# A change to a kernel

A Trainium2 kernel in Tile. Each change is traced through the code before it is run; then its result is given, and at the end why.

## The inputs

From the reference program:

~~~python
D_MODEL = 1024
BATCH = 1
SEQ = 1024
DEPTH = 1
D_MIX = D_MODEL
MLA_HEADS = 4
MLA_NOPE = 128
MLA_ROPE = 64
MLA_V = 128
MLA_WIDTH = MLA_HEADS * MLA_V
Q_LORA = 256
KV_LORA = 128
ROPE_THETA = 10000.0
Q_BLOCK = 128
RW_HEAD = 64
RW_WIDTH = D_MIX - MLA_WIDTH
RW_HEADS = RW_WIDTH // RW_HEAD
W_LORA = 64
A_LORA = 64
RW_GN_EPS = 64e-5
NORM_EPS = 1e-6
MLA_COLS = Q_LORA + KV_LORA + MLA_ROPE
RW_SHIFT_COLS = 3 * RW_WIDTH + W_LORA + A_LORA
GATE_COLS = D_MIX
D_IN = MLA_COLS + RW_SHIFT_COLS + GATE_COLS
kernel_name = 'hymba_mla_rwkv7_sandwich'
_first_inputs = setup_inputs
_narrow_inputs = setup_inputs
~~~

The reference program's inputs, by name, type and shape:

~~~text
x: float32 [1, 1024, 1024]
positions: int32 [1, 1024]
norm_pre_g: float32 [1, 1024]
w_in: float32 [1, 1024, 3136]
mla_q_norm_g: float32 [1, 256]
mla_w_uq: float32 [1, 256, 768]
mla_kv_norm_g: float32 [1, 128]
mla_w_ukv: float32 [1, 128, 1024]
rw_mu: float32 [1, 1664]
rw_w0: float32 [1, 512]
rw_w2: float32 [1, 64, 512]
rw_a0: float32 [1, 512]
rw_a2: float32 [1, 64, 512]
rw_k_k: float32 [1, 512]
rw_k_a: float32 [1, 512]
rw_r_k: float32 [1, 8, 64]
rw_ln_g: float32 [1, 512]
rw_ln_b: float32 [1, 512]
w_out: float32 [1, 1024, 1024]
norm_post_g: float32 [1, 1024]
~~~

## The kernel

This version passes the check below.

~~~python
import math
import concourse.bass as bass
import concourse.tile as tile
from concourse import mybir
F32 = mybir.dt.float32
F32R = mybir.dt.float32r
BF16 = mybir.dt.bfloat16
I32 = mybir.dt.int32
AF = mybir.ActivationFunctionType
ALU = mybir.AluOpType
AX = mybir.AxisListType
PSUM = bass.MemoryType.PSUM
DRAM = bass.MemoryType.DRAM
T = 1024
D = 1024
HALF = 512
CH = 64
NCH = HALF // CH
CO_R, CO_K, CO_V, CO_X, CO_Z = 448, 960, 1472, 1984, 2112
EPS = 1e-6
GN_EPS = 64e-5
LAM = math.exp(-0.5)
SCALE = 192 ** -0.5
V_MU_R, V_MU_K, V_MU_V, V_MU_X = 0, 4, 8, 12
V_W0, V_A0, V_KK, V_KA, V_RK, V_LG, V_LB = 13, 17, 21, 25, 29, 33, 37
V_PRE, V_QG, V_KVG = 41, 49, 51
NV = 52
C_ID, C_MA, C_CA, C_BO, C_CE, C_SC, C_IF = 0, 128, 256, 384, 512, 640, 1160
NC_ = 1192
TWO_PI_PARTS = (6.28125, 0.001934051513671875, 1.2552365660667419e-06, 1.5893254712295857e-08)
def hymba_layer(tc, x, pos, w_in, w_out, w_uq, w_ukv, vecs, w2, a2, consts, post_g, out, dbg=None):
    nc = tc.nc
    V, S, G, PE, SP = nc.vector, nc.scalar, nc.gpsimd, nc.tensor, nc.sync
    uid = [0]
    def alloc(pool, shape, tag, dt=F32, bufs=None):
        uid[0] += 1
        kw = {} if bufs is None else {"bufs": bufs}
        return pool.tile(list(shape), dt, tag=tag, name=f"{tag}_{uid[0]}", **kw)
    def bc(ap, shape):
        return ap.to_broadcast(list(shape))
    with tc.tile_pool(name="cst", bufs=1) as cp, \
            tc.tile_pool(name="dr", bufs=1, space=DRAM) as dp:
        cst = alloc(cp, (128, NC_), "cst")
        vec = alloc(cp, (128, NV), "vec")
        SP.dma_start(cst, consts)
        SP.dma_start(vec, vecs)
        ident = cst[:, C_ID:C_ID + 128]
        maskA = cst[:, C_MA:C_MA + 128]
        causal = cst[:, C_CA:C_CA + 128]
        bones = cst[:, C_BO:C_BO + 128]
        center = cst[:, C_CE:C_CE + 128]
        scmask = cst[:, C_SC:C_SC + 520]
        invf = cst[:, C_IF:C_IF + 32]
        epst = alloc(cp, (128, 2), "epst")
        V.memset(epst[:, 0:1], EPS)
        V.memset(epst[:, 1:2], GN_EPS)
        omm = alloc(cp, (128, 13), "omm")
        V.tensor_scalar(omm, vec[:, 0:13], -1.0, 1.0, ALU.mult, ALU.add)
        oka = alloc(cp, (128, 4), "oka")
        V.tensor_scalar(oka, vec[:, V_KA:V_KA + 4], -1.0, 1.0, ALU.mult, ALU.add)
        nkk = alloc(cp, (128, 4), "nkk")
        V.tensor_scalar(nkk, vec[:, V_KK:V_KK + 4], -1.0, 0.0, ALU.mult, ALU.add)
        plast = alloc(cp, (128, 13), "plast")
        V.memset(plast, 0.0)
        Sst = alloc(cp, (128, 4, 64), "Sst")
        V.memset(Sst, 0.0)
        zs = alloc(dp, (D, T), "zs")
        yrw = alloc(dp, (HALF, T), "yrw")
        cTd = alloc(dp, (2, 128, 3, HALF), "cTd")
        krd = alloc(dp, (2, 128, 4, 64), "krd")
        phase1(tc, locals())
        phase2(tc, locals())
        if dbg:
            for k_, v_ in dbg.items():
                SP.dma_start(v_, locals()[k_])
def phase1(tc, E):
    nc = tc.nc
    V, S, G, PE, SP = nc.vector, nc.scalar, nc.gpsimd, nc.tensor, nc.sync
    alloc, bc = E["alloc"], E["bc"]
    vec, omm, oka, nkk, plast, Sst = (E[k] for k in ("vec", "omm", "oka", "nkk", "plast", "Sst"))
    ident, maskA, bones, center, scmask = (E[k] for k in ("ident", "maskA", "bones", "center", "scmask"))
    epst, x, w_in, w2, a2 = (E[k] for k in ("epst", "x", "w_in", "w2", "a2"))
    zs, yrw, cTd, krd, dp = (E[k] for k in ("zs", "yrw", "cTd", "krd", "dp"))
    with tc.tile_pool(name="p1", bufs=1) as P1, \
            tc.tile_pool(name="p1ps", bufs=2, space=PSUM) as PP:
        def pj(shape=(128, 512)):
            return alloc(PP, shape, "pj", bufs=4)
        def wk(shape=(128, 512)):
            return alloc(PP, shape, "wk", bufs=2)
        def chp(shape=(128, 512)):
            return alloc(PP, shape, "ch", bufs=2)
        def col(c):
            return vec[:, c:c + 1]
        lora = {}
        for nm, src in (("w", w2), ("a", a2)):
            wf = alloc(P1, (128, 512), "wf", bufs=3)
            SP.dma_start(wf[0:64], src)
            SP.dma_start(wf[64:128], src)
            wh = alloc(P1, (128, 512), f"l{nm}h", F32R)
            wl = alloc(P1, (128, 512), f"l{nm}l", F32R)
            G.tensor_scalar(wh, wf, 1.0, 1.0, ALU.mult, ALU.mult)
            G.tensor_tensor(wl, wf, wh.bitcast(F32), ALU.subtract)
            lora[nm] = (wh, wl)
        def stage_a(h):
            uH = alloc(P1, (128, 8, HALF), "uH", F32R)
            uL = alloc(P1, (128, 8, HALF), "uL", F32R)
            for pr in range(2):
                xs = []
                for q in range(2):
                    t = h * 4 + pr * 2 + q
                    xt = alloc(P1, (128, D), "wf", bufs=3)
                    SP.dma_start(xt, x[t * 128:(t + 1) * 128, :])
                    junk = alloc(P1, (128, D), "junk", BF16)
                    ss = alloc(P1, (128, 1), "ss1", bufs=4)
                    S.activation(junk, xt, AF.Square, accum_out=ss)
                    sd = alloc(P1, (128, 1), "sd1", bufs=4)
                    S.activation(sd, ss, AF.Sqrt, bias=epst[:, 0:1], scale=1.0 / D)
                    rs = alloc(P1, (128, 1), "rs1", bufs=4)
                    V.reciprocal(rs, sd)
                    V.tensor_scalar_mul(xt, xt, rs)
                    xs.append(xt)
                for k2 in range(4):
                    ps = wk((128, 2, 256))
                    for kk in range(2):
                        kb = k2 * 2 + kk
                        for q in range(2):
                            PE.transpose(ps[:, kk, q * 128:(q + 1) * 128], xs[q][:, kb * 128:(kb + 1) * 128], ident)
                    for kk in range(2):
                        kb = k2 * 2 + kk
                        sl = slice(pr * 256, pr * 256 + 256)
                        S.activation(uH[:, kb, sl], ps[:, kk], AF.Copy, scale=col(V_PRE + kb))
                        V.scalar_tensor_tensor(uL[:, kb, sl], ps[:, kk], col(V_PRE + kb),
                                               uH[:, kb, sl].bitcast(F32), ALU.mult, ALU.subtract)
            return uH, uL
        def load_w(src, shape):
            wf = alloc(P1, shape, "wf", bufs=3)
            SP.dma_start(wf, src)
            wh = alloc(P1, shape, "wh", F32R, bufs=2)
            wl = alloc(P1, shape, "wl", F32R, bufs=2)
            G.tensor_scalar(wh, wf, 1.0, 1.0, ALU.mult, ALU.mult)
            G.tensor_tensor(wl, wf, wh.bitcast(F32), ALU.subtract)
            return wh, wl
        def proj(u, c0):
            uH, uL = u
            wh, wl = load_w(w_in[:, c0:c0 + 128].rearrange("(k p) n -> p k n", p=128), (128, 8, 128))
            ps = pj()
            n = 0
            for kb in range(8):
                for w_, u_ in ((wh, uH), (wh, uL), (wl, uH)):
                    PE.matmul(ps, w_[:, kb], u_[:, kb], start=(n == 0), stop=(n == 23))
                    n += 1
            return ps
        def shifted(ps, vi, tag, bufs):
            q = alloc(P1, (128, 512), "q", bufs=2)
            S.activation(q, ps, AF.Copy, scale=omm[:, vi:vi + 1])
            o = alloc(P1, (128, 512), tag, bufs=bufs)
            V.scalar_tensor_tensor(o[:, 1:512], ps[:, 0:511], col(vi), q[:, 1:512], ALU.mult, ALU.add)
            V.scalar_tensor_tensor(o[:, 0:1], plast[:, vi:vi + 1], col(vi), q[:, 0:1], ALU.mult, ALU.add)
            S.copy(plast[:, vi:vi + 1], ps[:, 511:512])
            return o
        def lora_in(h, u):
            px = shifted(proj(u, CO_X), V_MU_X, "px", 1)
            th = alloc(P1, (128, 512), "th")
            S.activation(th[0:64], px[0:64], AF.Tanh)
            xw = alloc(P1, (128, 512), "xw", F32R)
            xa = alloc(P1, (128, 512), "xa", F32R)
            V.tensor_copy(xw[0:64], th[0:64])
            V.tensor_tensor(xw[64:128], th[0:64], xw[0:64].bitcast(F32), ALU.subtract)
            V.tensor_copy(xa[64:128], px[64:128])
            V.tensor_tensor(xa[0:64], px[64:128], xa[64:128].bitcast(F32), ALU.subtract)
            return xw, xa
        def lora_mm(nm, xx, cb):
            wh, wl = lora[nm]
            ps = pj()
            PE.matmul(ps, wh[:, cb * 128:(cb + 1) * 128], xx, start=True, stop=False)
            PE.matmul(ps, wl[:, cb * 128:(cb + 1) * 128], xx, start=False, stop=True)
            return ps
        def group_tiles():
            return dict(
                LS=alloc(P1, (128, NCH, 2, 2, 128), "LS"),
                SV=alloc(P1, (128, NCH, 2, 2, 64), "SV"),
                BK=alloc(P1, (128, NCH, 2, 2, 64), "BK"),
                AB=alloc(P1, (128, NCH, 2, 128), "AB"),
                Dg=alloc(P1, (128, 2, NCH), "Dg", bufs=2),
                bv=[None, None],
            )
        def prep(h, u, xx, g, cl, gt):
            cb = 2 * g + cl
            LS, SV, BK, AB, Dg = (gt[k] for k in ("LS", "SV", "BK", "AB", "Dg"))
            xw, xa = xx
            pw = lora_mm("w", xw, cb)
            sg = alloc(P1, (128, NCH, 65), "sg")
            G.memset(sg[:, :, 0:1], 0.0)
            S.activation(sg[:, :, 1:65], pw.rearrange("p (c t) -> p c t", t=64), AF.Sigmoid, bias=col(V_W0 + cb))
            pa = lora_mm("a", xa, cb)
            a = alloc(P1, (128, 512), "a")
            S.activation(a, pa, AF.Sigmoid, bias=col(V_A0 + cb))
            cs = alloc(P1, (128, NCH, 65), "cs")
            V.tensor_tensor_scan(cs.rearrange("p c t -> p (c t)"), scmask, sg.rearrange("p c t -> p (c t)"),
                                 0.0, ALU.mult, ALU.add)
            Ed = alloc(P1, (128, NCH, 65), "Ed")
            S.activation(Ed, cs, AF.Exp, scale=-LAM)
            Ei = alloc(P1, (128, NCH, 64), "Ei")
            S.activation(Ei, cs[:, :, 1:65], AF.Exp, scale=LAM)
            V.tensor_copy(Dg[:, cl], Ed[:, :, 64])
            k = shifted(proj(u, CO_K + cb * 128), V_MU_K + cb, "k", 1)
            sq = alloc(P1, (128, 512), "sq")
            S.activation(sq, k, AF.Square, scale=col(V_KK + cb))
            pss = wk((128, 512))
            for c in range(NCH):
                for e in range(2):
                    r = slice(e * 64, e * 64 + 64)
                    PE.matmul(pss[r, c:c + 1], sq[r, c * 64:(c + 1) * 64], bones[r, e * 64:e * 64 + 1],
                              start=True, stop=True)
            rn = alloc(P1, (128, NCH), "rn", bufs=2)
            V.tensor_scalar_max(rn, pss[:, 0:NCH], 1e-24)
            V.reciprocal(rn, rn)
            rs = alloc(P1, (128, NCH, 2), "rs", bufs=2)
            G.memset(rs, 1.0)
            G.tensor_copy(rs[0:64, :, 0], rn[0:64])
            G.tensor_copy(rs[64:128, :, 1], rn[64:128])
            kf = alloc(P1, (128, 512), "kf")
            G.tensor_scalar(kf, a, col(V_KA + cb), oka[:, cb:cb + 1], ALU.mult, ALU.add)
            V.tensor_tensor(kf, k, kf, ALU.mult)
            aE = a
            V.tensor_tensor(aE, a, Ei.rearrange("p c t -> p (c t)"), ALU.mult)
            pl = alloc(P1, (128, NCH, 3, 64), "pl")
            k3 = k.rearrange("p (c t) -> p c t", t=64)
            V.scalar_tensor_tensor(pl[:, :, 1], k3, nkk[:, cb:cb + 1], aE.rearrange("p (c t) -> p c t", t=64),
                                   ALU.mult, ALU.mult)
            kf3 = kf.rearrange("p (c t) -> p c t", t=64)
            V.tensor_tensor(pl[0:64, :, 2], kf3[0:64], Ei[0:64], ALU.mult)
            V.tensor_tensor(pl[64:128, :, 0], kf3[64:128], Ei[64:128], ALU.mult)
            for e in range(2):
                r = slice(e * 64, e * 64 + 64)
                V.scalar_tensor_tensor(LS[r, :, cl, e, 0:64], k3[r], vec[r, V_KK + cb:V_KK + cb + 1], Ed[r, :, 0:64],
                                       ALU.mult, ALU.mult)
            rr = shifted(proj(u, CO_R + cb * 128), V_MU_R + cb, "r", 1)
            r3 = rr.rearrange("p (c t) -> p c t", t=64)
            for e in range(2):
                r = slice(e * 64, e * 64 + 64)
                V.tensor_tensor(LS[r, :, cl, e, 64:128], r3[r], Ed[r, :, 1:65], ALU.mult)
            rk = alloc(P1, (128, 512), "sq")
            V.scalar_tensor_tensor(rk, rr, col(V_RK + cb), kf, ALU.mult, ALU.mult)
            v = shifted(proj(u, CO_V + cb * 128), V_MU_V + cb, "v", 1)
            pb = pj()
            PE.matmul(pb, bones, rk, start=True, stop=True)
            bv = alloc(P1, (128, 512), "bv", bufs=3)
            V.tensor_tensor(bv, pb, v, ALU.mult)
            gt["bv"][cl] = bv
            pv = wk((128, 4, 128))
            for w_ in range(4):
                PE.transpose(pv[:, w_], v[:, w_ * 128:(w_ + 1) * 128], ident)
            S.copy(SV[64:128, 0::2, cl, 0, :], pv[0:64, :, 0:64])
            V.tensor_copy(SV[64:128, 1::2, cl, 0, :], pv[64:128, :, 0:64])
            S.copy(SV[0:64, 0::2, cl, 1, :], pv[0:64, :, 64:128])
            V.tensor_copy(SV[0:64, 1::2, cl, 1, :], pv[64:128, :, 64:128])
            for c4 in range(0, NCH, 4):
                pX = wk((128, 4, 128))
                pY = wk((128, 4, 128))
                for ci in range(4):
                    c = c4 + ci
                    for e in range(2):
                        r = slice(e * 64, e * 64 + 64)
                        o = slice(64 - e * 64, 128 - e * 64)
                        PE.matmul(pX[r, ci], pl[r, c, 1], LS[r, c, cl, e, :], start=True, stop=True)
                        PE.matmul(pY[o, ci], pl[r, c, 2 - 2 * e], LS[r, c, cl, e, :], start=True, stop=True)
                for ci in range(4):
                    c = c4 + ci
                    V.scalar_tensor_tensor(AB[:, c, cl], pX[:, ci], rn[:, c:c + 1], maskA, ALU.mult, ALU.mult)
                for e in range(2):
                    o = slice(64 - e * 64, 128 - e * 64)
                    V.tensor_tensor(LS[o, c4:c4 + 4, cl, e, :], pY[o],
                                    bc(maskA[o].unsqueeze(1), (64, 4, 128)), ALU.mult)
            for e in range(2):
                r = slice(e * 64, e * 64 + 64)
                pB = wk((128, NCH, 64))
                for c in range(NCH):
                    PE.transpose(pB[:, c], pl[r, c, 1 - e:3 - e].rearrange("p a b -> p (a b)"), ident[r, r])
                V.tensor_tensor(BK[:, :, cl, e], pB, bc(rs[:, :, e:e + 1], (128, NCH, 64)), ALU.mult)
        TT = alloc(P1, (128, NCH, 2, 64), "TT")
        G.memset(TT, 0.0)
        def inverse(h, g, gt):
            AB = gt["AB"]
            sa = alloc(E["dp"], (2, 2, NCH, 2, 32, 32), f"sa{h}{g}")
            sx = alloc(E["dp"], (2, NCH, 2, 32, 32), f"sx{h}{g}")
            st = alloc(E["dp"], (2, 2, NCH, 2, 32, 32), f"st{h}{g}")
            for e in range(2):
                for b in range(2):
                    p0 = e * 64 + b * 32
                    SP.dma_start(sa[e, b].rearrange("c l j t -> j (c l) t"),
                                 AB[p0:p0 + 32, :, :, b * 32:b * 32 + 32].rearrange("p c l t -> p (c l) t"))
            At = alloc(P1, (64, 32, 32), "At")
            SP.dma_start(At, sa.rearrange("e b c l j t -> (e b c l) j t"))
            X = alloc(P1, (64, 32, 32), "X")
            Xf = X.rearrange("p i c -> p (i c)")
            G.memset(X, 0.0)
            G.memset(Xf[:, 0::33], 1.0)
            for j in range(31):
                n, w = 31 - j, j + 1
                tmp = alloc(P1, (64, 256), "tmp", bufs=2)
                t3 = tmp[:, 0:n * w].rearrange("p (n w) -> p n w", w=w)
                V.tensor_tensor(t3, bc(At[:, j, j + 1:32].unsqueeze(2), (64, n, w)),
                                bc(X[:, j, 0:w].unsqueeze(1), (64, n, w)), ALU.mult)
                V.tensor_tensor(X[:, j + 1:32, 0:w], X[:, j + 1:32, 0:w], t3, ALU.add)
            Xt = alloc(P1, (64, 32, 32), "Xt")
            V.tensor_copy(Xt, X.rearrange("p i c -> p c i"))
            for e in range(2):
                SP.dma_start(sx[e].rearrange("c l i j -> (c l) i j"), X[e * 32:e * 32 + 16])
            SP.dma_start(st.rearrange("e b c l j t -> (e b c l) j t"), Xt)
            X1 = alloc(P1, (128, NCH, 2, 32), "X1")
            X2T = alloc(P1, (128, NCH, 32), "X2T")
            for e in range(2):
                p0 = e * 64
                SP.dma_start(X1[p0:p0 + 32].rearrange("p c l j -> p (c l) j"), sx[e].rearrange("c l i j -> i (c l) j"))
                for b in range(2):
                    SP.dma_start(TT[p0 + b * 32:p0 + b * 32 + 32, :, :, b * 32:b * 32 + 32].rearrange("p c l t -> p (c l) t"),
                                 st[e, b].rearrange("c l j t -> j (c l) t"))
                for cl in range(2):
                    q = cl * 2 + e
                    SP.dma_start(X2T[q * 32:q * 32 + 32], st[e, 1, :, cl].rearrange("c j t -> j c t"))
            pF = chp((128, NCH, 32))
            for c in range(NCH):
                for cl in range(2):
                    for e in range(2):
                        q = cl * 2 + e
                        r = slice(e * 64, e * 64 + 32)
                        PE.matmul(pF[q * 32:q * 32 + 32, c], AB[r, c, cl, 32:64], X1[r, c, cl], start=True, stop=True)
            F = alloc(P1, (128, NCH, 32), "F")
            V.tensor_copy(F, pF)
            for cl in range(2):
                pG = chp((128, NCH, 32))
                for c in range(NCH):
                    for e in range(2):
                        q = slice((cl * 2 + e) * 32, (cl * 2 + e) * 32 + 32)
                        r = slice(e * 64, e * 64 + 32)
                        PE.matmul(pG[r, c], F[q, c], X2T[q, c], start=True, stop=True)
                V.tensor_copy(TT[0:32, :, cl, 32:64], pG[0:32])
                S.copy(TT[64:96, :, cl, 32:64], pG[64:96])
        def chain(h, g, gt):
            LS, SV, BK, AB, Dg = (gt[k] for k in ("LS", "SV", "BK", "AB", "Dg"))
            YT = alloc(P1, (128, 2, HALF), "YT")
            ev = (slice(0, 64), slice(64, 128))
            G.tensor_copy(SV[0:64, 0, :, 0, :], Sst[0:64, 2 * g:2 * g + 2])
            G.tensor_copy(SV[64:128, 0, :, 1, :], Sst[64:128, 2 * g:2 * g + 2])
            for c in range(NCH):
                pR = chp((128, 2, 64))
                for cl in range(2):
                    for e in range(2):
                        PE.matmul(pR[ev[e], cl], LS[:, c, cl, e, 0:64], SV[:, c, cl, e], start=True, stop=True)
                Rs = alloc(P1, (128, 2, 64), "Rs", bufs=2)
                V.tensor_copy(Rs, pR)
                SD = alloc(P1, (128, 2, 64), "SD", bufs=2)
                for e in range(2):
                    G.tensor_tensor(SD[ev[e]], SV[ev[e], c, :, e, :], bc(Dg[ev[e], :, c:c + 1], (64, 2, 64)), ALU.mult)
                pU = chp((128, 2, 64))
                for cl in range(2):
                    for e in range(2):
                        PE.matmul(pU[ev[e], cl], TT[ev[e], c, cl], Rs[ev[e], cl], start=True, stop=True)
                pY = chp((128, 2, 64))
                for cl in range(2):
                    for e in range(2):
                        PE.matmul(pY[ev[e], cl], SV[:, c, cl, e], LS[:, c, cl, e, 64:128], start=(cl == 0), stop=False,
                                  skip_group_check=True)
                S.copy(SV[0:64, c, :, 0, :], pU[0:64])
                V.tensor_copy(SV[64:128, c, :, 1, :], pU[64:128])
                pS = chp((128, 2, 64))
                for cl in range(2):
                    for e in range(2):
                        PE.matmul(pS[ev[e], cl], BK[:, c, cl, e], SV[:, c, cl, e], start=True, stop=True)
                for cl in range(2):
                    for e in range(2):
                        PE.matmul(pY[ev[e], cl], SV[ev[e], c, cl, e], AB[ev[e], c, cl, 64:128], start=False, stop=True,
                                  skip_group_check=True)
                for e in range(2):
                    for cl in range(2):
                        dst = SV[ev[e], c + 1, cl, e, :] if c + 1 < NCH else Sst[ev[e], 2 * g + cl]
                        V.scalar_tensor_tensor(dst, pS[ev[e], cl], Dg[ev[e], cl, c:c + 1], SD[ev[e], cl],
                                               ALU.mult, ALU.add)
                S.copy(YT[:, :, c * 64:(c + 1) * 64], pY)
            for cl in range(2):
                cb = 2 * g + cl
                pc = chp()
                PE.matmul(pc, center, YT[:, cl], start=True, stop=True)
                ysq = alloc(P1, (128, 512), "ysq")
                S.activation(ysq, pc, AF.Square)
                pvv = chp()
                PE.matmul(pvv, bones, ysq, start=True, stop=True)
                rstd = alloc(P1, (128, 512), "rstd")
                S.activation(rstd, pvv, AF.Ln, bias=epst[:, 1:2], scale=1.0 / 64)
                S.activation(rstd, rstd, AF.Exp, scale=-0.5)
                yn = alloc(P1, (128, 512), "ysq")
                V.tensor_tensor(yn, pc, rstd, ALU.mult)
                V.scalar_tensor_tensor(yn, yn, col(V_LG + cb), gt["bv"][cl], ALU.mult, ALU.add)
                SP.dma_start(yrw[cb * 128:(cb + 1) * 128, h * HALF:(h + 1) * HALF], yn)
        def mla_in(h, u):
            uH, uL = u
            pss = [pj((128, 448)) for _ in range(4)]
            for k2 in range(4):
                wh, wl = load_w(w_in[k2 * 256:(k2 + 1) * 256, 0:448].rearrange("(k p) n -> p k n", p=128), (128, 2, 448))
                for t in range(4):
                    tk = slice(t * 128, (t + 1) * 128)
                    for kk in range(2):
                        kb = k2 * 2 + kk
                        PE.matmul(pss[t], uH[:, kb, tk], wh[:, kk], start=(kb == 0), stop=False, skip_group_check=True)
                        PE.matmul(pss[t], uH[:, kb, tk], wl[:, kk], start=False, stop=False, skip_group_check=True)
                        PE.matmul(pss[t], uL[:, kb, tk], wh[:, kk], start=False, stop=(kb == 7), skip_group_check=True)
            ss = alloc(P1, (128, 2, 4), "mss")
            cq = alloc(P1, (128, 4, 384), "cq")
            kr = alloc(P1, (128, 4, 64), "kr")
            for t in range(4):
                V.tensor_copy(cq[:, t], pss[t][:, 0:384])
                S.copy(kr[:, t], pss[t][:, 384:448])
                junk = alloc(P1, (128, 1024), "junk", BF16)
                S.activation(junk[:, 0:256], cq[:, t, 0:256], AF.Square, accum_out=ss[:, 0, t:t + 1])
                S.activation(junk[:, 256:384], cq[:, t, 256:384], AF.Square, accum_out=ss[:, 1, t:t + 1])
            SP.dma_start(krd[h], kr)
            S.activation(ss[:, 0], ss[:, 0], AF.Sqrt, bias=epst[:, 0:1], scale=1.0 / 256)
            S.activation(ss[:, 1], ss[:, 1], AF.Sqrt, bias=epst[:, 0:1], scale=1.0 / 128)
            V.reciprocal(ss, ss)
            for t in range(4):
                V.tensor_scalar_mul(cq[:, t, 0:256], cq[:, t, 0:256], ss[:, 0, t:t + 1])
                V.tensor_scalar_mul(cq[:, t, 256:384], cq[:, t, 256:384], ss[:, 1, t:t + 1])
            for b in range(3):
                ps = wk()
                for t in range(4):
                    PE.transpose(ps[:, t * 128:(t + 1) * 128], cq[:, t, b * 128:(b + 1) * 128], ident)
                cT = alloc(P1, (128, 512), "cT")
                S.activation(cT, ps, AF.Copy, scale=col(V_QG + b))
                SP.dma_start(cTd[h, :, b], cT)
        def zgate(h, u):
            for b in range(8):
                ps = proj(u, CO_Z + b * 128)
                zt = alloc(P1, (128, 512), "zt", bufs=2)
                S.activation(zt, ps, AF.Silu)
                SP.dma_start(zs[b * 128:(b + 1) * 128, h * HALF:(h + 1) * HALF], zt)
        for h in range(2):
            u = stage_a(h)
            xx = lora_in(h, u)
            for g in range(2):
                gt = group_tiles()
                for cl in range(2):
                    prep(h, u, xx, g, cl, gt)
                inverse(h, g, gt)
                chain(h, g, gt)
                if g == 0:
                    mla_in(h, u)
                else:
                    zgate(h, u)
def phase2(tc, E):
    nc = tc.nc
    V, S, G, PE, SP = nc.vector, nc.scalar, nc.gpsimd, nc.tensor, nc.sync
    alloc, bc = E["alloc"], E["bc"]
    vec, epst, ident, causal, invf = (E[k] for k in ("vec", "epst", "ident", "causal", "invf"))
    x, pos, w_out, w_uq, w_ukv, post_g, out = (E[k] for k in ("x", "pos", "w_out", "w_uq", "w_ukv", "post_g", "out"))
    zs, yrw, cTd, krd = (E[k] for k in ("zs", "yrw", "cTd", "krd"))
    with tc.tile_pool(name="pw", bufs=1) as PW, \
            tc.tile_pool(name="p2ps", bufs=2, space=PSUM) as PP:
        yT = alloc(PW, (128, 4, T), "yT")
        woH = alloc(PW, (128, 8, D), "woH", F32R)
        woL = alloc(PW, (128, 8, D), "woL", F32R)
        def ps_s():
            return alloc(PP, (128, 1024), "ss", bufs=2)
        def wk(shape=(128, 512)):
            return alloc(PP, shape, "wk", bufs=2)
        def acc(shape=(128, 512)):
            return alloc(PP, shape, "acc", bufs=2)
        def split(dst_h, dst_l, src, eng_h=None, eng_l=None):
            if eng_h is S:
                S.copy(dst_h, src)
            else:
                G.tensor_scalar(dst_h, src, 1.0, 1.0, ALU.mult, ALU.mult)
            (eng_l or V).tensor_tensor(dst_l, src, dst_h.bitcast(F32), ALU.subtract)
        with tc.tile_pool(name="pa", bufs=1) as PA:
            cqH = alloc(PA, (128, 2, T), "cqH", F32R)
            cqL = alloc(PA, (128, 2, T), "cqL", F32R)
            ckH = alloc(PA, (128, T), "ckH", F32R)
            ckL = alloc(PA, (128, T), "ckL", F32R)
            uqH = alloc(PA, (128, 2, 768), "uqH", F32R)
            uqL = alloc(PA, (128, 2, 768), "uqL", F32R)
            ukH = alloc(PA, (128, 1024), "ukH", F32R)
            ukL = alloc(PA, (128, 1024), "ukL", F32R)
            krT = alloc(PA, (128, 2, T), "krT", F32R)
            qrT = alloc(PA, (128, 4, T), "qrT", F32R)
            with tc.tile_pool(name="ps", bufs=1) as P2:
                posi = alloc(P2, (128, 8), "posi", I32)
                SP.dma_start(posi, pos)
                posf = alloc(P2, (128, 8), "posf")
                V.tensor_copy(posf, posi)
                sh = (128, 8, 32)
                ang = alloc(P2, sh, "ang")
                for t in range(8):
                    V.tensor_scalar_mul(ang[:, t], invf, posf[:, t:t + 1])
                kq = alloc(P2, sh, "kq")
                MAGIC = 12582912.0
                V.tensor_scalar_mul(kq, ang, 1.0 / (2 * math.pi))
                V.tensor_scalar_add(kq, kq, MAGIC)
                V.tensor_scalar_add(kq, kq, -MAGIC)
                for part in TWO_PI_PARTS:
                    V.scalar_tensor_tensor(ang, kq, -part, ang, ALU.mult, ALU.add)
                sint = alloc(P2, sh, "sint")
                cost = alloc(P2, sh, "cost")
                def wrap(dst, src, off):
                    V.tensor_scalar_add(dst, src, off)
                    V.tensor_scalar(kq, dst, math.pi, -2 * math.pi, ALU.is_gt, ALU.mult)
                    V.tensor_tensor(dst, dst, kq, ALU.add)
                    V.tensor_scalar(kq, dst, -math.pi, 2 * math.pi, ALU.is_lt, ALU.mult)
                    V.tensor_tensor(dst, dst, kq, ALU.add)
                    V.tensor_scalar(dst, dst, 3.1415925, -3.1415925, ALU.min, ALU.max)
                    S.activation(dst, dst, AF.Sin)
                wrap(sint, ang, 0.0)
                wrap(cost, ang, math.pi / 2)
                for h in range(2):
                    ct = alloc(P2, (128, 3, HALF), "ct", bufs=1)
                    SP.dma_start(ct, cTd[h])
                    sl = slice(h * HALF, (h + 1) * HALF)
                    split(cqH[:, :, sl], cqL[:, :, sl], ct[:, 0:2], S)
                    split(ckH[:, sl], ckL[:, sl], ct[:, 2], S)
                wf = alloc(P2, (128, 2, 768), "wf", bufs=2)
                SP.dma_start(wf, w_uq.rearrange("(k p) n -> p k n", p=128))
                split(uqH, uqL, wf)
                wf = alloc(P2, (128, 1024), "wf", bufs=2)
                SP.dma_start(wf, w_ukv)
                split(ukH, ukL, wf)
                krt = alloc(P2, (128, 8, 64), "krt")
                for h in range(2):
                    SP.dma_start(krt[:, h * 4:h * 4 + 4], krd[h])
                def rope(dst, src, nh, cs, sn):
                    t1 = alloc(P2, (128, 256), "rt1")
                    t2 = alloc(P2, (128, 256), "rt2")
                    n = 1
                    for s_ in src[..., 0:32].shape[1:]:
                        n *= s_
                    shp = list(src.shape[1:-1]) + [32]
                    a1 = t1[:, 0:n].rearrange("p (a b) -> p a b", b=32)
                    a2_ = t2[:, 0:n].rearrange("p (a b) -> p a b", b=32)
                    V.tensor_tensor(a1, src[:, :, 0:32], cs, ALU.mult)
                    V.tensor_tensor(a2_, src[:, :, 32:64], sn, ALU.mult)
                    V.tensor_tensor(dst[:, :, 0:32], a1, a2_, ALU.subtract)
                    t3 = alloc(P2, (128, 256), "rt1")
                    t4 = alloc(P2, (128, 256), "rt2")
                    a3 = t3[:, 0:n].rearrange("p (a b) -> p a b", b=32)
                    a4 = t4[:, 0:n].rearrange("p (a b) -> p a b", b=32)
                    V.tensor_tensor(a3, src[:, :, 32:64], cs, ALU.mult)
                    V.tensor_tensor(a4, src[:, :, 0:32], sn, ALU.mult)
                    V.tensor_tensor(dst[:, :, 32:64], a3, a4, ALU.add)
                kro = alloc(P2, (128, 8, 64), "kro")
                rope(kro, krt, 8, cost, sint)
                kst = alloc(P2, (128, 2, 8, 2, 64), "kst")
                krr = alloc(P2, (128, 8, 64), "krr", F32R)
                S.copy(krr, kro)
                for d_ in range(2):
                    G.tensor_scalar(kst[:, 0, :, d_], krr.bitcast(F32), 1.0, 1.0, ALU.mult, ALU.mult)
                    V.tensor_tensor(kst[:, 1, :, d_], kro, krr.bitcast(F32), ALU.subtract)
                for p_ in range(2):
                    for t4 in range(2):
                        ps = wk()
                        for t in range(4):
                            PE.transpose(ps[:, t * 128:(t + 1) * 128],
                                         kst[:, p_, t4 * 4 + t].rearrange("p d c -> p (d c)"), ident)
                        S.copy(krT[:, p_, t4 * 512:(t4 + 1) * 512], ps)
                uqr_h = uqH.rearrange("p k (h c) -> p k h c", c=192)
                uqr_l = uqL.rearrange("p k (h c) -> p k h c", c=192)
                for t in range(8):
                    tk = slice(t * 128, (t + 1) * 128)
                    ps = acc((128, 4, 64))
                    n = 0
                    for kb in range(2):
                        for l_, r_ in ((cqH, uqr_h), (cqH, uqr_l), (cqL, uqr_h)):
                            PE.matmul(ps, l_[:, kb, tk], r_[:, kb, :, 128:192], start=(n == 0), stop=(n == 5))
                            n += 1
                    qo = alloc(P2, (128, 4, 64), "qo", bufs=2)
                    rope(qo, ps, 4, bc(cost[:, t].unsqueeze(1), (128, 4, 32)), bc(sint[:, t].unsqueeze(1), (128, 4, 32)))
                    qs = alloc(P2, (128, 4, 2, 64), "qs", bufs=2)
                    qrr = alloc(P2, (128, 4, 64), "qrr", F32R, bufs=2)
                    S.copy(qrr, qo)
                    G.tensor_scalar(qs[:, :, 0], qrr.bitcast(F32), 1.0, 1.0, ALU.mult, ALU.mult)
                    V.tensor_tensor(qs[:, :, 1], qo, qrr.bitcast(F32), ALU.subtract)
                    pt = wk((128, 4, 128))
                    for hd in range(4):
                        PE.transpose(pt[:, hd], qs[:, hd].rearrange("p d c -> p (d c)"), ident)
                    S.copy(qrT[:, :, tk], pt)
            with tc.tile_pool(name="ph", bufs=1) as P2:
                def head(hd):
                    qT = alloc(P2, (128, 2, T), "qT", F32R)
                    kT = alloc(P2, (128, 2, T), "kT", F32R)
                    vt = alloc(P2, (128, 2, 8, 128), "vt", F32R)
                    c0 = hd * 192
                    for t2 in range(2):
                        sl = slice(t2 * 512, (t2 + 1) * 512)
                        ps = acc()
                        n = 0
                        for kb in range(2):
                            for l_, r_ in ((uqH, cqH), (uqH, cqL), (uqL, cqH)):
                                PE.matmul(ps, l_[:, kb, c0:c0 + 128], r_[:, kb, sl], start=(n == 0), stop=(n == 5))
                                n += 1
                        S.copy(qT[:, 0, sl], ps)
                        V.tensor_tensor(qT[:, 1, sl], ps, qT[:, 0, sl].bitcast(F32), ALU.subtract)
                        ps = acc()
                        k0 = hd * 256
                        for n, (l_, r_) in enumerate(((ukH, ckH), (ukH, ckL), (ukL, ckH))):
                            PE.matmul(ps, l_[:, k0:k0 + 128], r_[:, sl], start=(n == 0), stop=(n == 2))
                        S.copy(kT[:, 0, sl], ps)
                        V.tensor_tensor(kT[:, 1, sl], ps, kT[:, 0, sl].bitcast(F32), ALU.subtract)
                        ps = acc((128, 4, 128))
                        for t in range(4):
                            tk = slice(t2 * 512 + t * 128, t2 * 512 + (t + 1) * 128)
                            for n, (l_, r_) in enumerate(((ckH, ukH), (ckH, ukL), (ckL, ukH))):
                                PE.matmul(ps[:, t], l_[:, tk], r_[:, k0 + 128:k0 + 256], start=(n == 0), stop=(n == 2))
                        S.copy(vt[:, 0, t2 * 4:t2 * 4 + 4], ps)
                        V.tensor_tensor(vt[:, 1, t2 * 4:t2 * 4 + 4], ps, vt[:, 0, t2 * 4:t2 * 4 + 4].bitcast(F32), ALU.subtract)
                    for g in range(4):
                        PH = alloc(P2, (128, 8, 256), "PH", F32R)
                        PL = alloc(P2, (128, 8, 256), "PL", F32R)
                        for qi in range(2):
                            i = 2 * g + qi
                            e = (i + 1) * 128
                            tk = slice(i * 128, e)
                            sc = ps_s()
                            for b0 in range(0, e, 512):
                                b1 = min(e, b0 + 512)
                                ks = slice(b0, b1)
                                for n, (l_, r_) in enumerate((
                                        (qT[:, 0, tk], kT[:, 0, ks]), (qT[:, 0, tk], kT[:, 1, ks]), (qT[:, 1, tk], kT[:, 0, ks]),
                                        (qrT[:, hd, tk], krT[:, 0, ks]), (qrT[:, hd, tk], krT[:, 1, ks]))):
                                    PE.matmul(sc[:, ks], l_, r_, start=(n == 0), stop=(n == 4))
                            V.tensor_tensor(sc[:, tk], sc[:, tk], causal, ALU.add)
                            mx = alloc(P2, (128, 1), "mx", bufs=4)
                            V.reduce_max(mx, sc[:, 0:e], axis=AX.X)
                            V.tensor_scalar_mul(mx, mx, -SCALE)
                            pr = alloc(P2, (128, T), "pr", bufs=2)
                            sm = alloc(P2, (128, 1), "sm", bufs=4)
                            S.activation(pr[:, 0:e], sc[:, 0:e], AF.Exp, bias=mx, scale=SCALE, accum_out=sm)
                            V.reciprocal(sm, sm)
                            V.tensor_scalar_mul(pr[:, 0:e], pr[:, 0:e], sm)
                            for b0 in range(0, i + 1, 4):
                                nb = min(4, i + 1 - b0)
                                pt = wk((128, 4, 128))
                                for j in range(nb):
                                    PE.transpose(pt[:, j], pr[:, (b0 + j) * 128:(b0 + j + 1) * 128], ident)
                                o = slice(qi * 128, qi * 128 + 128)
                                S.copy(PH[:, b0:b0 + nb, o], pt[:, 0:nb])
                                V.tensor_tensor(PL[:, b0:b0 + nb, o], pt[:, 0:nb], PH[:, b0:b0 + nb, o].bitcast(F32), ALU.subtract)
                        py = acc((128, 256))
                        nk = 2 * g + 2
                        for j in range(nk):
                            o = slice(128, 256) if j == nk - 1 else slice(0, 256)
                            for n, (l_, r_) in enumerate(((vt[:, 0, j], PH[:, j, o]), (vt[:, 0, j], PL[:, j, o]), (vt[:, 1, j], PH[:, j, o]))):
                                PE.matmul(py[:, o], l_, r_, start=(j == 0 and n == 0), stop=(j == nk - 1 and n == 2),
                                          skip_group_check=True)
                        zt = alloc(P2, (128, 256), "zt", bufs=2)
                        tk = slice(g * 256, (g + 1) * 256)
                        SP.dma_start(zt, zs[hd * 128:(hd + 1) * 128, tk])
                        V.tensor_tensor(yT[:, hd, tk], py, zt, ALU.mult)
                for hd in range(4):
                    head(hd)
        with tc.tile_pool(name="po", bufs=1) as P2:
            for kb in range(8):
                wf = alloc(P2, (128, D), "wf", bufs=2)
                SP.dma_start(wf, w_out[kb * 128:(kb + 1) * 128, :])
                split(woH[:, kb], woL[:, kb], wf, None, G)
            pg = alloc(P2, (128, D), "pg")
            SP.dma_start(pg, post_g.partition_broadcast(128))
            for t in range(8):
                tk = slice(t * 128, (t + 1) * 128)
                xr = alloc(P2, (128, D), "xr", bufs=2)
                SP.dma_start(xr, x[tk, :])
                yw = alloc(P2, (128, 4, 128), "yw", bufs=2)
                SP.dma_start(yw, yrw[:, tk].rearrange("(c p) t -> p c t", p=128))
                zw = alloc(P2, (128, 4, 128), "zw", bufs=2)
                SP.dma_start(zw, zs[HALF:, tk].rearrange("(c p) t -> p c t", p=128))
                for cb in range(4):
                    V.scalar_tensor_tensor(yw[:, cb], yw[:, cb], vec[:, V_LB + cb:V_LB + cb + 1], zw[:, cb], ALU.add, ALU.mult)
                wH = alloc(P2, (128, 8, 128), "ywH", F32R, bufs=2)
                wL = alloc(P2, (128, 8, 128), "ywL", F32R, bufs=2)
                split(wH[:, 0:4], wL[:, 0:4], yT[:, :, tk], S, G)
                split(wH[:, 4:8], wL[:, 4:8], yw, S, G)
                po = ps_s()
                for nb in range(2):
                    ns = slice(nb * 512, (nb + 1) * 512)
                    n = 0
                    for kb in range(8):
                        for l_, r_ in ((wH, woH), (wH, woL), (wL, woH)):
                            PE.matmul(po[:, ns], l_[:, kb], r_[:, kb, ns], start=(n == 0), stop=(n == 23))
                            n += 1
                junk = alloc(P2, (128, D), "junk", BF16)
                ss = alloc(P2, (128, 1), "oss", bufs=2)
                S.activation(junk, po, AF.Square, accum_out=ss)
                S.activation(ss, ss, AF.Sqrt, bias=epst[:, 0:1], scale=1.0 / D)
                V.reciprocal(ss, ss)
                o = alloc(P2, (128, D), "o", bufs=2)
                V.scalar_tensor_tensor(o, po, ss, pg, ALU.mult, ALU.mult)
                G.tensor_tensor(o, o, xr, ALU.add)
                SP.dma_start(out[tk, :], o)
INV_FREQ = [
    1.0, 0.7498942017555237, 0.5623413324356079, 0.4216965138912201, 0.3162277638912201, 0.23713737726211548,
    0.17782793939113617, 0.1333521455526352, 0.10000000149011612, 0.0749894231557846, 0.05623413249850273,
    0.04216964915394783, 0.03162277489900589, 0.023713737726211548, 0.017782794311642647, 0.013335213996469975,
    0.009999999776482582, 0.007498942315578461, 0.005623413249850273, 0.0042169648222625256, 0.003162277629598975,
    0.0023713738191872835, 0.0017782794311642647, 0.0013335214462131262, 0.0010000000474974513, 0.0007498941849917173,
    0.000562341301701963, 0.0004216965171508491, 0.0003162277571391314, 0.00023713737027719617, 0.00017782794020604342,
    0.0001333521504420787]
def _constants():
    import numpy as np
    c = np.zeros((128, NC_), np.float32)
    p = np.arange(128)
    c[:, C_ID:C_ID + 128] = np.eye(128)
    j, t = (p % 64)[:, None], np.arange(64)[None, :]
    c[:, C_MA:C_MA + 64] = j < t
    c[:, C_MA + 64:C_MA + 128] = j <= t
    c[:, C_CA:C_CA + 128] = np.where(p[:, None] >= p[None, :], 0.0, -1e30)
    same = (p[:, None] // 64) == (p[None, :] // 64)
    c[:, C_BO:C_BO + 128] = same
    c[:, C_CE:C_CE + 128] = np.eye(128) - same / 64.0
    c[:, C_SC:C_SC + 520] = (np.arange(520) % 65 != 0)[None, :]
    c[:, C_IF:C_IF + 32] = np.array(INV_FREQ, np.float32)[None, :]
    return c
def _arrays(inputs):
    import numpy as np
    g = {k: np.asarray(v) for k, v in inputs.items()}
    def cols(v):
        return np.asarray(v).reshape(-1, 128).T
    mu = g["rw_mu"][0]
    vecs = np.concatenate([
        cols(mu[0:512]), cols(mu[512:1024]), cols(mu[1024:1536]), cols(mu[1536:1664]),
        cols(g["rw_w0"][0]), cols(g["rw_a0"][0]), cols(g["rw_k_k"][0]), cols(g["rw_k_a"][0]),
        cols(g["rw_r_k"][0]), cols(g["rw_ln_g"][0]), cols(g["rw_ln_b"][0]),
        cols(g["norm_pre_g"][0]), cols(g["mla_q_norm_g"][0]), cols(g["mla_kv_norm_g"][0])], axis=1)
    return {
        "x": g["x"][0], "pos": g["positions"].reshape(8, 128).T, "w_in": g["w_in"][0], "w_out": g["w_out"][0],
        "w_uq": g["mla_w_uq"][0], "w_ukv": g["mla_w_ukv"][0], "vecs": vecs, "w2": g["rw_w2"][0], "a2": g["rw_a2"][0],
        "consts": _constants(), "post_g": g["norm_post_g"][0],
    }
def kernel(**inputs):
    import numpy as _np
    import concourse.bacc as _bacc
    import concourse.tile as _tile
    from concourse import mybir as _mybir
    from concourse.bass_utils import run_bass_kernel_spmd as _run
    nc = _bacc.Bacc("TRN2", target_bir_lowering=False, num_devices=1)
    arrays, args = {}, []
    for name, a in _arrays(inputs).items():
        a = _np.ascontiguousarray(a)
        arrays[f"in_{name}_dram"] = a
        args.append(nc.dram_tensor(f"in_{name}_dram", a.shape, _mybir.dt.from_np(a.dtype), kind="ExternalInput").ap())
    o = nc.dram_tensor("out_0_dram", (T, D), _mybir.dt.float32, kind="ExternalOutput").ap()
    with _tile.TileContext(nc) as tc:
        hymba_layer(tc, *args, o)
    r = _run(nc, [arrays], core_ids=[0])
    return r.results[0]["out_0_dram"].reshape(1, T, D)
~~~

## The check

Each version is built for the chip and then run in the instruction-level simulator with its race detector on. The run must end, and the outputs must be finite and agree with the reference within bounds. A version can fail by a data race, a semaphore race, a deadlock, NaN or inf, wrong values, a read of memory that it has not written, or a refusal by the build. The simulator fills memory that was never written with NaN and refuses most reads of bytes that still belong to an earlier tile. Tile gives a tile its slot at its first write; tiles of one tag take their slots in the order in which the code first writes them, while other ready work may be reordered; a deadlock over slots is found when the kernel is built.

## Change 1, to the kernel above

~~~diff
--- before.py
+++ after.py
@@ -84,11 +84,11 @@
     with tc.tile_pool(name="p1", bufs=1) as P1, \
             tc.tile_pool(name="p1ps", bufs=2, space=PSUM) as PP:
         def pj(shape=(128, 512)):
-            return alloc(PP, shape, "pj", bufs=4)
+            return alloc(PP, shape, "pj", bufs=3)
         def wk(shape=(128, 512)):
             return alloc(PP, shape, "wk", bufs=2)
         def chp(shape=(128, 512)):
-            return alloc(PP, shape, "ch", bufs=2)
+            return alloc(PP, shape, "ch", bufs=3)
         def col(c):
             return vec[:, c:c + 1]
         lora = {}
@@ -348,6 +348,11 @@
                 for cl in range(2):
                     for e in range(2):
                         PE.matmul(pR[ev[e], cl], LS[:, c, cl, e, 0:64], SV[:, c, cl, e], start=True, stop=True)
+                pY = chp((128, 2, 64))
+                for cl in range(2):
+                    for e in range(2):
+                        PE.matmul(pY[ev[e], cl], SV[:, c, cl, e], LS[:, c, cl, e, 64:128], start=(cl == 0), stop=False,
+                                  skip_group_check=True)
                 Rs = alloc(P1, (128, 2, 64), "Rs", bufs=2)
                 V.tensor_copy(Rs, pR)
                 SD = alloc(P1, (128, 2, 64), "SD", bufs=2)
@@ -357,11 +362,6 @@
                 for cl in range(2):
                     for e in range(2):
                         PE.matmul(pU[ev[e], cl], TT[ev[e], c, cl], Rs[ev[e], cl], start=True, stop=True)
-                pY = chp((128, 2, 64))
-                for cl in range(2):
-                    for e in range(2):
-                        PE.matmul(pY[ev[e], cl], SV[:, c, cl, e], LS[:, c, cl, e, 64:128], start=(cl == 0), stop=False,
-                                  skip_group_check=True)
                 S.copy(SV[0:64, c, :, 0, :], pU[0:64])
                 V.tensor_copy(SV[64:128, c, :, 1, :], pU[64:128])
                 pS = chp((128, 2, 64))
@@ -395,7 +395,7 @@
                 SP.dma_start(yrw[cb * 128:(cb + 1) * 128, h * HALF:(h + 1) * HALF], yn)
         def mla_in(h, u):
             uH, uL = u
-            pss = [pj((128, 448)) for _ in range(4)]
+            pss = [pj((128, 448)) for _ in range(3)] + [wk((128, 448))]
             for k2 in range(4):
                 wh, wl = load_w(w_in[k2 * 256:(k2 + 1) * 256, 0:448].rearrange("(k p) n -> p k n", p=128), (128, 2, 448))
                 for t in range(4):
@@ -428,8 +428,8 @@
                 cT = alloc(P1, (128, 512), "cT")
                 S.activation(cT, ps, AF.Copy, scale=col(V_QG + b))
                 SP.dma_start(cTd[h, :, b], cT)
-        def zgate(h, u):
-            for b in range(8):
+        def zgate(h, u, b0, b1):
+            for b in range(b0, b1):
                 ps = proj(u, CO_Z + b * 128)
                 zt = alloc(P1, (128, 512), "zt", bufs=2)
                 S.activation(zt, ps, AF.Silu)
@@ -445,8 +445,9 @@
                 chain(h, g, gt)
                 if g == 0:
                     mla_in(h, u)
+                    zgate(h, u, 0, 3)
                 else:
-                    zgate(h, u)
+                    zgate(h, u, 3, 8)
 def phase2(tc, E):
     nc = tc.nc
     V, S, G, PE, SP = nc.vector, nc.scalar, nc.gpsimd, nc.tensor, nc.sync
~~~

### Trace

1. The diff, hunk by hunk.
 - `pj` goes from `bufs=4` to `bufs=3`; `chp` from `bufs=2` to `bufs=3` (PSUM pool `p1ps`, tags "pj" and "ch").
 - In `chain`, the allocation of `pY` and its four opening matmuls move from after the `pU` matmuls to before `Rs`.
 - In `mla_in`, `pss` becomes three "pj" tiles and one "wk" tile of shape (128, 448).
 - `zgate` takes `b0, b1` and loops `range(b0, b1)`.
 - The caller runs `zgate(h, u, 0, 3)` after `mla_in` at g == 0 and `zgate(h, u, 3, 8)` at g == 1.

2. PSUM space. Each tile is at most 128 x 512 fp32, 2 KiB per partition, one bank. Before: 4 + 2 + 2 = 8. After: 3 + 2 + 3 = 8. The Trainium skill's PSUM page gives 8 banks per partition, so phase 1 fits exactly. (128, 448) fp32 is 1792 bytes, padded to a bank. `p2ps` opens after `p1ps` closes. No space fault.

3. Do three "pj" slots suffice outside `mla_in`? `prep` holds `pw`, read by one Sigmoid; `pa`, likewise; then `proj` tiles, each released after `shifted` reads it three times; then `pb`, read by one multiply. Each is consumed before or soon after the next is written, and no consumer waits on a later "pj" tile. At most one is live by need. Closed.

4. "ch" rotation in `chain`. Order of first writes per chunk is now pR, pY, pU, pS (before pR, pU, pY, pS). With three slots, c = 0: pR slot 0, pY slot 1, pU slot 2, pS must take a freed slot. pR is freed after `V.tensor_copy(Rs, pR)`, which precedes pU in data flow. So pS takes pR's slot; its matmuls need `SV` updated from pU, which needs pU only. Next chunk: c = 1's pR needs a slot; pU is freed by its two copies, and SV for c + 1 comes from pS. pY(0) is freed by `S.copy(YT...)`, which needs the closing pY matmuls, which need `SV` after the pU copies and nothing later. No cycle: pY(1) needs a slot from pU(0), pY(0) or pS(0), all freed by work written before. Last chunk c = 7 is the same. The tail uses pc and pvv per cl: two live, three slots. `inverse` uses pF, pG, pG, one live at a time. Closed.

5. Does the moved pY read the right data? The opening matmuls read `SV[:, c, cl, e]` and `LS[:, c, cl, e, 64:128]`. In the old place they stood before `S.copy(SV[0:64, c, :, 0, :], pU[0:64])` and `V.tensor_copy(SV[64:128, c, :, 1, :], pU[64:128])`, so they saw the state half (rows 0:64 for e = 0) and the v half. In the new place they still precede both copies and follow the state write, `dst = SV[ev[e], c + 1, cl, e, :]` of the previous chunk or the G copies for c = 0. SD reads the same state and writes SD only; between new and old place nothing writes SV or LS. Same values; Tile adds the write-after-read order against the copies.

6. The accumulation bits of pY. cl = 0 matmuls have `start=True`, clearing bank x quadrants of rows ev[e]; cl = 1 has `start=False`. For e = 0: cl 0 clears rows 0:64 and sets columns 0:64; e = 1 does rows 64:128 likewise. cl = 1 at columns 64:128 finds clear bits and overwrites. The closing matmuls use `start=False` and add. Matmuls between them now also include pU's, with `start=True`. Does pU share pY's bank? pY is live until its `S.copy`, and each tile owns a whole bank, so pU clears another bank. pS likewise was already between. Finite and equal sums.

7. `mla_in` with three "pj" and a "wk". All four accumulate at once: `pss[0..2]` take all three "pj" slots, `pss[3]` one of two "wk" slots. The k2 loop calls `load_w`, which uses SBUF only, so no further "pj" or "wk" is written until the group ends. The readers `V.tensor_copy(cq[:, t], pss[t][:, 0:384])` and `S.copy(kr[:, t], ...)` free them. Then `ps = wk()` for b = 0, 1, 2 uses the other slot and then the freed one. `pss[3]` is allocated in order; first writes in "wk" order: the preceding `pB` tiles from `prep`, then pss[3] at k2 = 0, t = 3, then ps. Earlier "pj" users (`pb`) and "wk" users (`pB`) have readers written earlier. Can a "wk" or "pj" writer inside chain hold things? chain uses only "ch". No cycle. Flags: per t, kb == 0 starts, and kb == 7 stops; the bank of pss[3] is its own.

8. `zgate` split. Union over both calls per h: b = 0..2 then 3..7, 8 blocks, rows b*128 of `zs`, columns of h. All of zs is written before phase 2 reads it. `u` is still needed at g = 0: `uH, uL` have one buffer, and the next `stage_a` comes after g = 1, so they are live. Later `prep` for g = 1 also reads u. Tags: "zt" bufs=2, "wf" bufs=3, "wh"/"wl" bufs=2, "pj". The load order is wf, wh, wl per `proj`.

9. "wh"/"wl" shape: mla_in uses (128, 2, 448), zgate (128, 8, 128); both rotate by tag, sized at the max, 1024 elements, as before. Does zgate at g = 0 wait on anything of g = 1? Its `zt` store to `zs` depends only on Silu. `CO_Z + b*128` = 2112 + 896 + 128 = 3136 at b = 7, equal to D_IN = 448 + 1664 + 1024. Closed.

10. PE order and the "ch" slots against `PE` in-order issue: pY's matmuls at c now stand ahead of pU's, and need one free slot. At c = 1 pR takes the oldest-freed; live by then: pS(0) until the `dst` writes, pY(0) until `S.copy(YT...)`. pR(1) depends on the dst writes anyway; pY(1) then takes pS(0)'s or pY(0)'s slot, both released by earlier V and S work. The S copy to YT waits only for PE matmuls written before. No PE instruction waits on one behind it.

11. Bank collisions: two engines meet in a bank only within one tile or where a later tile takes a freed slot, and Tile serialises those; the moved pY has a separate bank from pR, which V reads meanwhile. Row tiles: pY's opening matmuls contract all 128 partitions, while the closing ones contract 64-row halves, `SV[ev[e], ...]` into rows ev[e] of the output. For e = 0 row tile 0 writes rows 0:64; e = 1 row tile 64 writes rows 64:128: disjoint quadrants, and unchanged in kind.

12. Weighing. Nothing found fails. The riskiest new access is the early pY group held open across pU, closed by its own bank and by SV being overwritten only after its reads; next is pss[3] in "wk", closed by no "wk" write falling inside the k2 loop. The forecast is a pass.

Verdict before the run: it passes the check (chance of passing: 94 in 100).

### Result

The version passed the check.

## Why change 1 passed

A near version deadlocked:

~~~text
DeadlockException: Deadlock detected!
Tile sg_339_1822 (needed by I-1823, InstMemset from kernel.py::193) is waiting for a slot of tag 'sg' of pool 'p1' (bufs=1); all of that tag's slots are held by sg_298_1572.
Tile wh_259_1345 (needed by I-1347, InstTensorScalarPtr from kernel.py::140) is waiting for a slot of tag 'wh' of pool 'p1' (bufs=2); all of that tag's slots are held by wh_253_1285, wh_256_1315.
Tile wf_282_1496 (needed by I-1497, InstDMACopy from kernel.py::137) is waiting for a slot of tag 'wf' of pool 'p1' (bufs=3); all of that tag's slots are held by wf_258_1343, wf_261_1373, wf_277_1462.
[cut]
~~~

From that version to this one:

~~~diff
--- before.py
+++ after.py
@@ -396,5 +396,5 @@
         def mla_in(h, u):
             uH, uL = u
-            pss = [pj((128, 448)) for _ in range(4)]
+            pss = [pj((128, 448)) for _ in range(3)] + [wk((128, 448))]
             for k2 in range(4):
                 wh, wl = load_w(w_in[k2 * 256:(k2 + 1) * 256, 0:448].rearrange("(k p) n -> p k n", p=128), (128, 2, 448))
~~~

With `pj` cut to `bufs=3`, `mla_in` still keeps four accumulators open through its whole `k2` loop, because each gets matmuls from kb = 0 to kb = 7 and is read only afterwards. The line that keeps this right is `pss = [pj((128, 448)) for _ in range(3)] + [wk((128, 448))]`: three tiles fill "pj", and the fourth takes one of the two "wk" slots. No other "pj" or "wk" tile is written inside that loop, and the later `ps = wk()` has the second "wk" slot.

The near version differs only in asking "pj" for four. The fourth accumulator's first matmul, at k2 = 0, t = 3, needs a slot that frees only when one of the first three is read, after k2 = 3. The first `wh` and `wl` are read by the blocked matmuls of t = 3, so they stay held, and the loads for later k2 run out of slots. That fits the message: `wh_259_1345` waits while `wh_253_1285` and `wh_256_1315` are held, and a "wf" tile waits behind them. The "sg" wait likely follows, since `prep` for the next group needs a "pj" tile before its sigmoid can run. The printed part is cut and shows no "pj" line, so that link comes from the code.

On a chip. No chip run of this version is shown, and a pass in the simulator leaves that open.

The trace in hindsight. The forecast was right. Step 7 decided it: four accumulators open at once, three in "pj" and one in "wk", with only SBUF loads inside the loop. The near version's deadlock confirms that this line carries the change. Steps 4 and 10 hold on recount: pS takes the slot of pR, whose only reader is the copy into `Rs`. The pass settles the doubts of steps 5 and 6 on pY's earlier reads and bits, and of step 8 on the split `zgate`, for the simulator.

To carry over. When a change lowers a PSUM tag's `bufs`, count the tiles of that tag that stay open together across a loop before any is read, and find the slot for each one beyond the new count.
